# A change to a kernel

A Trainium2 kernel in Tile for eight cores. Each change is traced through the code before it is run; then its result is given, and at the end why.

## The inputs

From the reference program:

~~~python
D_MODEL = 1024
BATCH = 1
SEQ = 2048
DEPTH = 1
D_MIX = 2 * D_MODEL
D_SSD = D_MIX // 2
SSD_HEAD_DIM = 64
SSD_HEADS = D_SSD // SSD_HEAD_DIM
SSD_GROUPS = 2
HEADS_PER_GROUP = SSD_HEADS // SSD_GROUPS
D_STATE = 128
SSD_CONV = 4
CHUNK = 128
D_XBC = D_SSD + 2 * SSD_GROUPS * D_STATE
D_CF = D_MIX - D_SSD
CF_KERNEL = 31
D_FF = 4 * D_MODEL
D_IN_PROJ = D_SSD + D_XBC + SSD_HEADS + 2 * D_CF
EPS = 1e-5
kernel_name = "hymba_style_ssd_conformer_hybrid"
_first_inputs = setup_float32
_narrow_inputs = setup_float32
~~~

The reference program's inputs, by name, type and shape, before any split over the cores:

~~~text
x: bfloat16 [1, 2048, 1024]
c: bfloat16 [1, 1024]
w_ada: bfloat16 [1, 1024, 6144]
b_ada: bfloat16 [1, 6144]
norm_mix_w: bfloat16 [1, 1024]
w_in: bfloat16 [1, 1024, 4624]
conv_ssd_w: bfloat16 [1, 4, 1536]
conv_ssd_b: bfloat16 [1, 1536]
dt_bias: bfloat16 [1, 16]
a_log: bfloat16 [1, 16]
d_skip: bfloat16 [1, 16]
ssd_norm_w: bfloat16 [1, 1024]
conv_cf_w: bfloat16 [1, 31, 1024]
conv_cf_b: bfloat16 [1, 1024]
cf_ln_w: bfloat16 [1, 1024]
cf_ln_b: bfloat16 [1, 1024]
w_out: bfloat16 [1, 2048, 1024]
norm_mlp_w: bfloat16 [1, 1024]
w_mlp1: bfloat16 [1, 1024, 4096]
w_mlp2: bfloat16 [1, 4096, 1024]
norm_final_w: bfloat16 [1024]
~~~

## The kernel

This version passes the check below. Parts that the changes do not touch are left out, as marked.

~~~python
import contextlib
import random
import concourse.bass as bass
import concourse.tile as tile
from concourse import mybir
from concourse.kernels.custom_comms.operand import get_peer_info
from concourse.libnrt import ArmIdentity
F32 = mybir.dt.float32
BF = mybir.dt.bfloat16
AF = mybir.ActivationFunctionType
OP = mybir.AluOpType
AX = mybir.AxisListType
P = 128
D = 1024
KB = 8
T = 256
HALO = 4
UH = 32
UE = T + UH
TE = T + HALO
SEQ = 2048
DFF = 4096
NH = 16
EPS = 1e-5
GROUPS = [list(range(8))]
C_Z, C_XBC, C_DT, C_A, C_B, C_END = 0, 1024, 2560, 2576, 3600, 4624
def input_shard_spec():
    ax = ("core_a", "core_b", "hbm")
    return {
        "w_ada": (None, ax, None),
        "c": (None, ax),
    }
class Arena:
    def __init__(self, pool, limit):
        self.pool, self.limit, self.specs, self.off = pool, limit, {}, {}
    def want(self, name, shape, dtype, t0, t1, at=None):
        n = 1
        for s in shape[1:]:
            n *= s
        size = (n * mybir.dt.size(dtype) + 31) // 32 * 32
        self.specs[name] = (shape, dtype, t0, t1, size, at)
# ... lines 42 to 71 left out
    def __call__(self, name):
        shape, dtype, _, _, _, _ = self.specs[name]
        return self.pool.tile(list(shape), dtype, name=name, tag=name, offset=self.off[name])
def kernel(tc, ins, outs):
# ... lines 76 to 78 left out
    V, S, G, PE, SY = nc.vector, nc.scalar, nc.gpsimd, nc.tensor, nc.sync
    with (
        tc.tile_pool(name="big", bufs=1) as big,
# ... lines 82 to 84 left out
        tc.tile_pool(name="dram", bufs=1, space=bass.MemoryType.DRAM) as dram,
        contextlib.ExitStack() as stack,
    ):
        stack.enter_context(tc.manual_schedule(engines={mybir.EngineType.SP, mybir.EngineType.Pool, mybir.EngineType.DVE,
                                                       mybir.EngineType.Activation, mybir.EngineType.PE}))
        A = Arena(big, 207 * 1024)
        W = A.want
# ... lines 92 to 142 left out
        W("hT", [P, KB, TE], BF, 10, 84)
        W("dtv", [16, T], F32, 12, 24)
        W("la", [16, T], F32, 12, 24)
        W("acs", [16, T], F32, 12, 24)
        W("wst", [16, T], F32, 12, 24)
        W("onesr", [16, T], F32, 0, 24)
        W("acs3", [80, T], BF, 0, 62)
        W("midb", [16, T], BF, 12, 24)
        W("dgd", [16, 16], F32, 12, 24)
        W("acsr", [16, T], F32, 12, 24)
        W("selc", [80, 16], BF, 0, 62)
        W("tokp", [P, 6, 16], F32, 12, 62)
# ... lines 155 to 222 left out
        def ps(pool, shape, dtype=F32):
            tag = {id(pmm): "mm", id(pr): "r", id(pt): "t"}[id(pool)]
            tp_n[0] += 1
            return pool.tile(list(shape), dtype, tag=tag, name=f"{tag}{tp_n[0]}")
        SYNC = mybir.DependencyInfo(mybir.DependencyClass.Sync, mybir.DependencyReason.DATA)
        bulk_q = []
        def bulk(dst, src):
            ins_ = SY.dma_start(out=dst, in_=src)
            if len(bulk_q) >= 3:
                tc.add_manual_dep(ins_.ins, bulk_q[-3].ins.name, SYNC, reason="paced load")
            bulk_q.append(ins_)
            return ins_
        identf = A("identf")
        G.memset(identf[:], 0.0)
        G.affine_select(out=identf[:], in_=identf[:], compare_op=OP.not_equal, fill=1.0,
                        base=0, pattern=[[-1, P]], channel_multiplier=1)
        @contextlib.contextmanager
        def exchange(dst):
            with tc.collective(replica_groups=GROUPS, shared_outs=[dst], sems=1) as cc:
                def send(src, **kw):
                    inc = cc.remote_dma_broadcast_einops(dst, src, remote_sem=cc.sems[0], **kw)
                    cc.wait_inc(cc.sems[0], inc, acquire=[dst])
                yield send
        def mod_partial(wt, nblk):
            pm = ps(pt, [P, nblk])
            for j in range(nblk):
                PE.matmul(pm[:, j:j + 1], lhsT=wt[:, j * P:(j + 1) * P], rhs=cab[:, 0:1], start=True, stop=True)
            return pm
        mr0 = A("mr0")
        first_exchange = contextlib.ExitStack()
        send = first_exchange.enter_context(exchange(mr0[:, 0:8, :]))
        identb = A("identb")
        V.tensor_copy(identb[:], identf[:])
        smallf = A("smallf")
        V.memset(smallf[:, 0:4], 1.0)
        halom = A("halom")
        G.memset(halom[:], 1.0)
        G.memset(halom[:, 0:1], 0.0)
        mhalf = A("mhalf")
        G.memset(mhalf[:], -0.5)
        zero = A("zero")
        G.memset(zero[:], 0.0)
        epsc = A("epsc")
        G.memset(epsc[:], EPS)
        onesb = A("onesb")
        for j, v in enumerate((1.0, 1.0 / 512, 1.0 / D)):
            G.memset(onesb[:, j:j + 1], v)
        onesr = A("onesr")
        G.memset(onesr[:], 1.0)
        acs3 = A("acs3")
        G.memset(acs3[:], 0.0)
        selc = A("selc")
        G.memset(selc[:], 0.0)
        for base in (0, -32, -64):
            G.affine_select(out=selc[:], in_=selc[:], compare_op=OP.not_equal, fill=1.0,
                            base=base, pattern=[[-1, 16]], channel_multiplier=1)
        sel16 = A("sel16")
        V.tensor_reduce(out=sel16[:], in_=identf[:].rearrange("p (r q) -> p q r", q=16), axis=AX.X, op=OP.add)
        trim = A("trim")
        G.memset(trim[:], 1.0)
        G.affine_select(out=trim[:], in_=trim[:], compare_op=OP.is_ge, fill=0.0,
                        base=0, pattern=[[1, P]], channel_multiplier=-1)
        m32 = A("m32")
        G.memset(m32[:], 0.0)
        for base in (0, -32, -64, -96):
            G.affine_select(out=m32[:], in_=m32[:], compare_op=OP.not_equal, fill=0.5,
                            base=base, pattern=[[-1, 32]], channel_multiplier=1)
        ca, cin = A("ca"), A("cin")
        SY.dma_start(out=cin[:], in_=ins["c"].rearrange("o k -> k o"), allow_slow_non_contiguous=True)
        pid_s = nc.sync.partition_id()
        pid_v = nc.vector.partition_id()
        wada0, wada1 = A("wada0"), A("wada1")
        for q in range(2):
            S.dma_start(out=wada0[:, q * 1024:(q + 1) * 1024], in_=ins["w_ada"][0, :, q * 1024:(q + 1) * 1024])
        prow, prowb, prow2 = A("prow"), A("prowb"), A("prow2")
        r0 = 0
        PO = {}
        prm = []
        for nm, cnt in (("b_ada", 48), ("norm_mix_w", 8), ("norm_mlp_w", 8), ("conv_ssd_b", 12),
                        ("ssd_norm_w", 8), ("conv_cf_b", 8), ("cf_ln_w", 8), ("cf_ln_b", 8)):
            prm.append((nm, r0, cnt))
            PO[nm] = r0
            r0 += cnt
        def load_prm(eng, lst):
            for nm, r, cnt in lst:
                dst = prow[r:r + cnt, :] if r < 56 else prowb[r - 56:r - 56 + cnt, :]
                eng.dma_start(out=dst, in_=ins[nm][0, :].rearrange("(b p) -> b p", p=P))
        warm = A("warm")
        V.memset(warm[:], 0.0)
        S.activation(out=warm[:], in_=warm[:], func=AF.Exp)
        S.activation(out=ca[:, 0:1], in_=cin[:], func=AF.Tanh, scale=0.5)
        xt = A("xt")
        xh = A("xh")
        for t in range(2):
            SY.dma_start(out=xt[:, t, :], in_=x[0, bass.ds(pid_s * T + t * P, P), :])
        SY.dma_start(out=xh[:], in_=x[0, bass.ds((pid_s * T + (SEQ - HALO)) % SEQ, HALO), :])
        hml = A("hml")
        V.tensor_copy(hml[:], halom[:, bass.ds(pid_v, 1)])
        ccr = A("ccr")
        V.memset(ccr[0:1, :], 0.0)
        wxbc, wglu, wz = A("wxbc"), A("wglu"), A("wz")
        w3 = w_in[0].rearrange("(kb p) c -> p kb c", p=P)
        SY.dma_start(out=wxbc[:, :, 1536:1552], in_=w3[:, :, C_DT:C_A])
        hd, hdb = A("hd"), A("hdb")
        load_prm(SY, prm[0:2])
        SY.dma_start(out=prow2[:], in_=ins["conv_ssd_w"][0].rearrange("k (b p) -> (k b) p", p=P))
        V.tensor_scalar(out=ca[:, 1:2], in0=ca[:, 0:1], scalar1=0.5, scalar2=0.5, op0=OP.mult, op1=OP.add)
        cab = A("cab")
        V.tensor_tensor(out=cab[:, 0:1], in0=ca[:, 1:2], in1=cin[:], op=OP.mult)
        params = A("params")
        scw = A("scw")
        mod = A("mod")
        def warm_pe(n, cols, pool=pmm):
            pw = ps(pool, [P, 512])
            for _ in range(n):
                PE.matmul(pw[:, 0:cols], lhsT=wada0[:, 0:P], rhs=wada0[:, 0:cols], start=True, stop=True)
        def mod_finish(nblk, mr, lo):
            V.tensor_reduce(out=mod[:, lo:lo + nblk], in_=mr[:].rearrange("p r j -> p j r"), axis=AX.X, op=OP.add)
        mp0 = A("mp0")
        ms_copy = S.copy(mp0[:], mod_partial(wada0, 16)[:])
        warm_pe(3, 512)
        send(mp0[:], repeat="R p f -> S p R f")
        first_exchange.close()
        for j, nm in enumerate(("dt_bias", "a_log")):
            SY.dma_start(out=hdb[:, j:j + 1], in_=ins[nm][0, :].rearrange("(h o) -> h o", o=1),
                         allow_slow_non_contiguous=True)
        load_prm(SY, prm[2:4])
        first = bulk(wxbc[:, :, 1024:1280], w3[:, :, C_XBC + 1024:C_XBC + 1280])
        tc.add_manual_dep(first.ins, ms_copy.ins.name, SYNC, reason="behind the first exchange")
        bulk(wxbc[:, :, 1280:1536], w3[:, :, C_XBC + 1280:C_XBC + 1536])
        load_prm(SY, prm[4:8])
        for q in range(4):
            bulk(wxbc[:, :, q * 256:(q + 1) * 256], w3[:, :, C_XBC + q * 256:C_XBC + (q + 1) * 256])
            if q == 1:
                SY.dma_start(out=ccr[1:32, :], in_=ins["conv_cf_w"][0])
        for q in range(2):
            bulk(wada1[:, q * 2048:(q + 1) * 2048], ins["w_ada"][0, :, 2048 + q * 2048:4096 + q * 2048])
        ud = [dram.tile([n * P, UE], BF, name=f"ud{b}") for b, n in enumerate((4, 2, 2))]
        for u, n in zip(ud, (4, 2, 2)):
            SY.dma_start(out=u[:].rearrange("(i p) n -> p i n", p=P)[:, :, 0:UH], in_=zero[:, 0:n, :])
        dskip, dskipb = A("dskip"), A("dskipb")
        for hh in range(2):
            SY.dma_start(
                out=dskipb[hh * 64:(hh + 1) * 64, :],
                in_=ins["d_skip"][0, :].rearrange("(b h) -> h b", h=2)[hh:hh + 1, :].broadcast_to([64, 8]),
                allow_slow_non_contiguous=True)
        for q in range(4):
            for b, c0 in ((1, C_B), (0, C_A)):
                bulk(wglu[:, :, b * D + q * 256:b * D + (q + 1) * 256], w3[:, :, c0 + q * 256:c0 + (q + 1) * 256])
        for q in range(4):
            bulk(wz[:, :, q * 256:(q + 1) * 256], w3[:, :, q * 256:(q + 1) * 256])
        wo = [A("wo0"), A("wo1")]
        wov = ins["w_out"][0].rearrange("(kb p) c -> p kb c", p=P)
        def load_wo(i):
            for q in range(4):
                bulk(wo[i][:, 2 * q:2 * q + 2, :], wov[:, 8 * i + 2 * q:8 * i + 2 * q + 2, :])
        for q in (1, 0):
            load_wo(q)
        xs, xsh = A("xs"), A("xsh")
        sqj = A("sqj")
        ss = smallf
        def rstd_cols(dst, src, n, p=P):
            V.tensor_scalar(out=dst, in0=src, scalar1=EPS, scalar2=None, op0=OP.add)
            G.tensor_tensor(out=dst, in0=dst, in1=mhalf[0:p, 0:n], op=OP.pow)
        V.scalar_tensor_tensor(out=sqj[:], in0=xt[:, 0, :], scalar=1.0 / D, in1=xt[:, 0, :], op0=OP.mult, op1=OP.mult,
                               accum_out=ss[:, 0:1])
        S.activation(out=xs[:, 1, 0:512], in_=xt[:, 1, 0:512], func=AF.Square, scale=1.0 / 32, accum_out=ss[:, 1:2])
        rstd_cols(ss[:, 4:5], ss[:, 0:1], 1)
        V.scalar_tensor_tensor(out=sqj[:, 512:D], in0=xt[:, 1, 512:D], scalar=1.0 / D, in1=xt[:, 1, 512:D],
                               op0=OP.mult, op1=OP.mult, accum_out=ss[:, 3:4])
        S.activation(out=xsh[:], in_=xh[:], func=AF.Square, scale=1.0 / 32, accum_out=ss[0:HALO, 2:3])
        warm_pe(1, 512)
        pp = ps(pr, [P, 56], BF)
        PE.transpose(pp[:], prow[:], identb[0:56, 0:56])
        V.tensor_copy(params[:, 0:56], pp[:])
        V.tensor_copy(mr0[:, 8, :], pp[:, 0:16])
        pp2 = ps(pr, [P, 48], BF)
        PE.transpose(pp2[:], prow2[:], identb[0:48, 0:48])
        V.scalar_tensor_tensor(out=ss[:, 5:6], in0=ss[:, 1:2], scalar=EPS, in1=ss[:, 3:4], op0=OP.add, op1=OP.add)
        G.tensor_tensor(out=ss[:, 5:6], in0=ss[:, 5:6], in1=mhalf[:, 0:1], op=OP.pow)
        V.tensor_scalar(out=xs[:, 0, :], in0=xt[:, 0, :], scalar1=ss[:, 4:5], scalar2=None, op0=OP.mult)
        V.tensor_scalar(out=ss[0:HALO, 6:7], in0=ss[0:HALO, 2:3], scalar1=EPS, scalar2=None, op0=OP.add)
        G.tensor_tensor(out=ss[0:HALO, 6:7], in0=ss[0:HALO, 6:7], in1=mhalf[0:HALO, 0:1], op=OP.pow)
        G.tensor_tensor(out=ss[0:HALO, 6:7], in0=ss[0:HALO, 6:7], in1=hml[0:HALO, :], op=OP.mult)
        V.tensor_scalar(out=xs[:, 1, :], in0=xt[:, 1, :], scalar1=ss[:, 5:6], scalar2=None, op0=OP.mult)
        warm_pe(10, 128)
        KA, KV = (0, 1, 3, 6), (2, 4, 5, 7)
        pxs = [ps(pmm, [P, 4, T], BF) for _ in range(2)]
        pxh = ps(pr, [P, KB, HALO], BF)
        def x_view(k):
            return pxs[0][:, KA.index(k), :] if k in KA else pxs[1][:, KV.index(k), :]
        def x_cols(k, t):
            cs = slice(k * P, (k + 1) * P)
            if t < 0:
                PE.transpose(pxh[:, k, :], xsh[:, cs], identb[0:HALO, 0:HALO])
            else:
                PE.transpose(x_view(k)[:, t * P:(t + 1) * P], xs[:, t, cs], identb[:])
        for k in range(KB):
            x_cols(k, 0)
        for k in range(KB):
            x_cols(k, 1)
        mod_finish(16, mr0, 0)
        amlp, hm, hhf = A("amlp"), A("hm"), A("hhf")
        V.scalar_tensor_tensor(out=mod[:, 8:16], in0=mod[:, 8:16], scalar=1.0,
                               in1=params[:, PO["norm_mix_w"]:PO["norm_mix_w"] + 8], op0=OP.add, op1=OP.mult)
        V.tensor_scalar(out=hm[:, 0:8], in0=mod[:, 0:8], scalar1=hml[:], scalar2=None, op0=OP.mult)
        hT = A("hT")
        V.tensor_scalar(out=xsh[:], in0=xh[:], scalar1=ss[0:HALO, 6:7], scalar2=None, op0=OP.mult)
        for k in range(KB):
            x_cols(k, -1)
        warm_pe(1, 256, pr)
        def halo_cols():
            for j, (op, by) in enumerate(((OP.mult, mod[:, 8:16]), (OP.add, hm[:, 0:8]))):
                V.tensor_tensor(out=(hT if j else hhf)[:, :, 0:HALO], in0=(hhf if j else pxh)[:],
                                in1=by.unsqueeze(2).broadcast_to([P, KB, HALO]), op=op)
        halo_cols()
        for k in KA:
            S.activation(out=hT[:, k, HALO:TE], in_=x_view(k), func=AF.Identity, scale=mod[:, 8 + k:9 + k],
                         bias=mod[:, k:k + 1])
        V.tensor_copy(scw[:], pp2[:])
        dgx = A("dgx")
        PEM = [8, 9, 10, 11, 0, 2, 4, 6, 7]
        scm = scw[:].rearrange("p (k m) -> p m k", m=12)
        for i, m in enumerate(PEM):
            G.tensor_tensor(out=dgx[:, 4 * i:4 * i + 4, :], in0=identb[:].unsqueeze(1).broadcast_to([P, 4, P]),
                            in1=scm[:, m, :].unsqueeze(2).broadcast_to([P, 4, P]), op=OP.mult)
        for k in KV:
            V.tensor_scalar(out=hT[:, k, HALO:TE], in0=x_view(k), scalar1=mod[:, 8 + k:9 + k], scalar2=mod[:, k:k + 1],
                            op0=OP.mult, op1=OP.add)
        V.tensor_copy(hd[:, 0:2], hdb[:])
        S.activation(out=hd[:, 2:3], in_=hd[:, 1:2], func=AF.Exp)
        pdt = ps(pt, [16, T])
        xorder = [8, 9, 10, 11, 1, 0, 3, 2, 5, 4, 6, 7]
        pa2 = [ps(pmm, [P, 260]) for _ in range(2)]
        for k in range(KB):
            for j in range(2):
                m = xorder[j]
                PE.matmul(pa2[j][:], lhsT=wxbc[:, k, m * P:(m + 1) * P], rhs=hT[:, k, :],
                          start=(k == 0), stop=(k == KB - 1))
        xbT, xbS = A("xbT"), A("xbS")
        cb0 = PO["conv_ssd_b"]
        tokp = A("tokp")
        cva = [A("cva0"), A("cva1")]
        def xbc_proj(m, pa=None):
            if pa is None:
                pa = ps(pmm, [P, 260])
                for k in range(KB):
                    PE.matmul(pa[:], lhsT=wxbc[:, k, m * P:(m + 1) * P], rhs=hT[:, k, :],
                              start=(k == 0), stop=(k == KB - 1))
            if m not in PEM:
                cv = cva[m // 2 % 2]
                V.tensor_scalar(out=cv[:], in0=pa[:, 1:1 + T], scalar1=scw[:, m:m + 1], scalar2=None, op0=OP.mult)
                for k in range(1, 4):
                    V.scalar_tensor_tensor(out=cv[:], in0=pa[:, 1 + k:1 + k + T], scalar=scw[:, k * 12 + m:k * 12 + m + 1],
                                           in1=cv[:], op0=OP.mult, op1=OP.add)
                S.activation(out=xbS[:, m, :], in_=cv[:], func=AF.Silu, bias=params[:, cb0 + m:cb0 + m + 1])
            elif m % 2:
                S.copy(xbT[:, m, :], pa[:])
            else:
                V.tensor_copy(xbT[:, m, :], pa[:])
        for j in range(2):
            xbc_proj(xorder[j], pa2[j])
        for k in range(KB):
            PE.matmul(pdt[:], lhsT=wxbc[:, k, 1536:1552], rhs=hT[:, k, HALO:TE], start=(k == 0), stop=(k == KB - 1))
        dtv, la, acs, wst = (A(n) for n in ("dtv", "la", "acs", "wst"))
        S.activation(out=dtv[:], in_=pdt[:], func=AF.Softplus, bias=hd[:, 0:1])
        V.tensor_scalar(out=la[:], in0=dtv[:], scalar1=hd[:, 2:3], scalar2=-1.0, op0=OP.mult, op1=OP.mult)
        V.tensor_tensor_scan(out=acs[:], data0=onesr[:], data1=la[:], initial=0.0, op0=OP.mult, op1=OP.add)
        acsr, mid = A("acsr"), A("midb")
        Dt, dgd = A("Dt"), A("dgd")
        S.activation(out=wst[:], in_=acs[:], func=AF.Exp, scale=-1.0, bias=acs[:, T - 1:T])
        V.tensor_scalar(out=dgd[:], in0=identf[0:16, 0:16], scalar1=acs[:, T - 1:T], scalar2=None, op0=OP.mult)
        V.tensor_copy(acs3[0:16, :], acs[:])
        V.tensor_tensor(out=acsr[:], in0=acs[:], in1=acs3[0:16, :], op=OP.subtract)
        V.tensor_tensor(out=wst[:], in0=wst[:], in1=dtv[:], op=OP.mult)
        V.tensor_copy(acs3[32:48, :], acsr[:])
        V.tensor_copy(mid[:], acsr[:])
        V.tensor_tensor(out=acs3[64:80, :], in0=acsr[:], in1=mid[:], op=OP.subtract)
        pid_a = nc.scalar.partition_id()
        def xbc_conv(m):
            if m not in PEM:
                return
            pc = ps(pr, [P, T])
            for k in range(4):
                PE.matmul(pc[:], lhsT=dgx[:, PEM.index(m) * 4 + k, :], rhs=xbT[:, m, 1 + k:1 + k + T],
                          start=(k == 0), stop=(k == 3))
            S.activation(out=xbS[:, m, :], in_=pc[:], func=AF.Silu, bias=params[:, cb0 + m:cb0 + m + 1])
        def dt_rows():
            pD = ps(pt, [P, 16])
            PE.matmul(pD[:], lhsT=onesr[:, 0:P], rhs=dgd[:], start=True, stop=True)
            S.activation(out=Dt[:], in_=pD[:], func=AF.Exp)
            ptk = ps(pr, [P, 6, 16])
            for j, src in enumerate((acs, dtv, wst)):
                for t in range(2):
                    PE.transpose(ptk[:, 2 * j + t, :], src[:, t * P:(t + 1) * P], identf[0:16, 0:16])
            V.tensor_scalar(out=tokp[:, 0:2, :], in0=ptk[:, 0:2, :], scalar1=-1.0, scalar2=None, op0=OP.mult)
            V.tensor_copy(tokp[:, 2:6, :], ptk[:, 2:6, :])
        cw = A("cw")
        cwq = cw[:].rearrange("p (b q g) -> p b q g", q=4, g=8)
        def cw_copies():
            pcw = ps(pt, [P, 8, 32], BF)
            for b in range(8):
                PE.transpose(pcw[:, b, :], ccr[:, b * P:(b + 1) * P], identb[0:32, 0:32])
            for s in range(4):
                for q in range(4):
                    src = pcw[32 * q:32 * q + 32].rearrange("p b (g s) -> p b g s", s=4)[:, :, :, s]
                    S.copy(cwq[32 * s:32 * s + 32, :, q, :], src)
        cfw = A("cfw")
        def cfw_build(lo, hi):
            for h in range(lo, hi):
                G.tensor_tensor(out=cfw[:, h * 16:(h + 1) * 16, :],
                                in0=m32[:].unsqueeze(1).broadcast_to([P, 16, 32]),
                                in1=cw[:, h * 16:(h + 1) * 16].unsqueeze(2).broadcast_to([P, 16, 32]), op=OP.mult)
        for n_, m in enumerate(xorder):
            if n_ >= 2:
                xbc_proj(m)
            if n_ == 6:
                cw_copies()
            if n_ == 3:
                dt_rows()
                pp3 = ps(pr, [P, 52], BF)
                PE.transpose(pp3[:], prowb[:], identb[0:52, 0:52])
                V.tensor_copy(params[:, 56:108], pp3[:])
            if n_ >= 4:
                xbc_conv(xorder[n_ - 4])
        mp1, mr1 = A("mp1"), A("mr1")
        with exchange(mr1[:, 0:8, :]) as send:
            cfw_build(0, 8)
            V.tensor_copy(mp1[:], mod_partial(wada1, 32)[:])
            V.tensor_copy(mr1[:, 8, :], params[:, 16:48])
            send(mp1[:], repeat="R p f -> S p R f")
        for m in xorder[8:]:
            xbc_conv(m)
        V.tensor_copy(dskip[:], dskipb[:])
        cbm = A("cbm")
        btok = A("btok")
        pbt = ps(pt, [P, 4, P], BF)
        for g in range(2):
            for t in range(2):
                PE.transpose(pbt[:, 2 * g + t, :], xbS[:, 8 + g, t * P:(t + 1) * P], identb[:])
        V.tensor_copy(btok[:].rearrange("p g t n -> p (g t) n"), pbt[:])
        xdt, xw = A("xdt"), A("xw")
        pay, rcv = A("pay"), A("rcv")
        V.tensor_copy(pay[:, :, P:P + 4].bitcast(F32), Dt[:].rearrange("p (b h) -> p b h", h=2))
        pxts = []
        for t in range(2):
            pxt = ps(pmm, [P, D], BF)
            for b in range(8):
                PE.transpose(pxt[:, b * P:(b + 1) * P], xbS[:, b, t * P:(t + 1) * P], identb[:])
            pxts.append(pxt)
        def xscaled(dst, t, j):
            V.tensor_tensor(out=dst[:, t, :].rearrange("p (h d) -> p h d", d=64),
                            in0=pxts[t][:].rearrange("p (h d) -> p h d", d=64),
                            in1=tokp[:, j + t, :].unsqueeze(2).broadcast_to([P, 16, 64]), op=OP.mult)
        for t in range(2):
            xscaled(xw, t, 4)
        E, EA = A("E"), A("EA")
        segs = [A("seg0"), A("seg1")]
        y1 = A("y1")
        def e_rows(hp):
            pR = ps(pr, [P, 2, T])
            for j in range(2):
                h = 2 * hp + j
                PE.matmul(pR[:, j, :], lhsT=selc[:, h:h + 1].broadcast_to([80, P]), rhs=acs3[:], start=True, stop=True)
            sg = segs[hp % 2]
            for j in range(2):
                h = 2 * hp + j
                for t in range(2):
                    V.tensor_scalar(out=sg[:, j, t, :], in0=pR[:, j, t * P:(t + 1) * P],
                                    scalar1=tokp[:, t, h:h + 1], scalar2=0.0, op0=OP.add, op1=OP.min)
            return pR
        def e_exps(hp, pR):
            S.activation(out=EA[:, 2 * hp:2 * hp + 2, :], in_=pR[:], func=AF.Exp)
            for j in range(2):
                h = 2 * hp + j
                S.activation(out=E[:, h, P:T], in_=pR[:, j, P:T], func=AF.Exp, bias=tokp[:, 0, h:h + 1])
            S.activation(out=E[:, 2 * hp:2 * hp + 2, :].rearrange("p h (b l) -> p h b l", l=P)[:, :, 0:3:2, :],
                         in_=segs[hp % 2][:], func=AF.Exp)
        def y_weights(hp):
            g = hp // 4
            V.tensor_tensor(out=E[:, 2 * hp:2 * hp + 2, :], in0=E[:, 2 * hp:2 * hp + 2, :],
                            in1=cbm[:, g:g + 1, :].broadcast_to([P, 2, 384]), op=OP.mult)
        def y_diag(hp):
            py = ps(pt, [P, T])
            for j in range(2):
                h = 2 * hp + j
                rows = slice(64 * j, 64 * j + 64)
                PE.matmul(py[rows, :], lhsT=xdt[:, 0, h * 64:(h + 1) * 64], rhs=E[:, h, 0:T],
                          start=True, stop=False)
                PE.matmul(py[rows, P:T], lhsT=xdt[:, 1, h * 64:(h + 1) * 64], rhs=E[:, h, T:384],
                          start=False, stop=True)
            V.scalar_tensor_tensor(out=y1[:, hp, :], in0=xbS[:, hp, :], scalar=dskip[:, hp:hp + 1],
                                   in1=py[:], op0=OP.mult, op1=OP.add)
        uT = A("uT")
        ths = [A("th0"), A("th1")]
        U4 = A("U4")
        w1 = {}
        w1v = ins["w_mlp1"][0].rearrange("(kb p) c -> p kb c", p=P)
        def load_w1(idx):
            for i in idx:
                w1[i] = A(f"w1_{i}")
                for h in range(2):
                    bulk(w1[i][:, 4 * h:4 * h + 4, :], w1v[:, 4 * h:4 * h + 4, i * 512:(i + 1) * 512])
        def u4_write(b, lo, hi):
            SY.dma_start(out=ud[b][:].rearrange("(i p) n -> p i n", p=P)[:, :, UH:UE], in_=uT[:, lo:hi, :])
            for arm in tc.SwitchCoreId([mybir.EngineType.Pool], n=512):
                chip = [ArmIdentity(k, n=512) for k in range(arm - arm % 8, arm - arm % 8 + 8)]
                by_rank = {a.logical % 8: a for a in chip}
                rank = arm.logical % 8
                if rank < 7:
                    to = get_peer_info(arm.pa, by_rank[rank + 1].pa)
                    hc.remote_dma_fused([bass.RemoteDMATransfer(
                        dma_engine_mask=to.peer_dma_mask,
                        pieces=[([bass.Src(uT[:, i, T - UH:T])],
                                 [bass.Dst(ud[b][(i - lo) * P:(i - lo + 1) * P, 0:UH], rid=to.peer_routing_id,
                                           pnc=to.peer_pid, write_sem=hc.sems[b].sem)]) for i in range(lo, hi)])])
                if rank:
                    hc.wait_inc(hc.sems[b], get_peer_info(by_rank[rank - 1].pa, arm.pa).peer_dma_mask.bit_count(),
                                acquire=[ud[b][:, 0:UH]])
        def u4_load(b, lo, hi):
            src = ud[b][:].rearrange("(g c) n -> c g n", c=32)
            for s in range(4):
                SY.dma_start(out=U4[32 * s:32 * s + 32, 4 * lo:4 * hi, :], in_=src[:, :, s + 1:s + 285])
        def ssd_scan():
            pre, hs = A("pre"), A("hs")
            G.memset(pre[:, 0, :], 0.0)
            dec = rcv[:, :, P:P + 4].bitcast(F32)
            G.tensor_copy(hs[:, 1, :], rcv[:, 0, 0:P])
            for j in range(1, 7):
                nxt = hs[:, j + 1, :]
                G.tensor_tensor(out=nxt.rearrange("p (h c) -> p h c", h=2), in0=hs[:, j, :].rearrange("p (h c) -> p h c", h=2),
                                in1=dec[:, j, :].unsqueeze(2).broadcast_to([P, 2, 64]), op=OP.mult)
                G.tensor_tensor(out=nxt, in0=nxt, in1=rcv[:, j, 0:P], op=OP.add)
            G.tensor_copy(pre[:, 1:8, :], hs[:, 1:8, :])
            inc = hc.remote_dma_broadcast_einops(hin[:], pre[:], remote_sem=hc.sems[3], rearrange="R p S f -> S p R f")
            hc.wait_inc(hc.sems[3], inc, acquire=[hin[:]])
        def glu_mm(i):
            pa = ps(pmm, [P, T])
            pb = ps(pmm, [P, T])
            for k in range(KB):
                PE.matmul(pb[:], lhsT=wglu[:, k, D + i * P:D + (i + 1) * P], rhs=hT[:, k, HALO:TE],
                          start=(k == 0), stop=(k == KB - 1))
            for k in range(KB):
                PE.matmul(pa[:], lhsT=wglu[:, k, i * P:(i + 1) * P], rhs=hT[:, k, HALO:TE],
                          start=(k == 0), stop=(k == KB - 1))
            return pa, pb
        for t in range(2):
            xscaled(xdt, t, 2)
        gmb = A("gmb")
        pR = e_rows(0)
        pab = glu_mm(0)
        with exchange(rcv[:]) as send:
            cfw_build(8, 10)
            for g in range(2):
                pS = ps(pr if g else pt, [P, 512])
                for t in range(2):
                    PE.matmul(pS[:], lhsT=btok[:, g, t, :], rhs=xw[:, t, g * 512:(g + 1) * 512],
                              start=(t == 0), stop=(t == 1))
                S.copy(pay[:, 4 * g:4 * g + 4, 0:P], pS[:].rearrange("p (b c) -> p b c", c=P))
            send(pay[:], rearrange="R p S f -> S p R f")
        cfw_build(10, 16)
        for g in range(2):
            pcb = ps(pt, [P, 384])
            Bt, Ct = xbS[:, 8 + g, :], xbS[:, 10 + g, :]
            PE.matmul(pcb[:, 0:T], lhsT=Bt[:, 0:P], rhs=Ct[:], start=True, stop=True)
            PE.matmul(pcb[:, T:384], lhsT=Bt[:, P:T], rhs=Ct[:, P:T], start=True, stop=True)
            V.tensor_tensor(out=cbm[:, g, 0:P], in0=pcb[:, 0:P], in1=trim[:], op=OP.mult)
            V.tensor_copy(cbm[:, g, P:T], pcb[:, P:T])
            V.tensor_tensor(out=cbm[:, g, T:384], in0=pcb[:, T:384], in1=trim[:], op=OP.mult)
        e_exps(0, pR)
        hin = A("hin")
        halo = contextlib.ExitStack()
        hc = halo.enter_context(tc.collective(replica_groups=GROUPS, shared_outs=[hin[:], *(u[:] for u in ud)], sems=4))
        for i in range(8):
            if i:
                pab = glu_mm(i)
            pa, pb = pab
            th = ths[i % 2]
            S.activation(out=th[:], in_=pb[:], func=AF.Tanh, scale=0.5)
            if i < 7:
                pR = e_rows(i + 1)
            V.scalar_tensor_tensor(out=uT[:, i, :], in0=th[:], scalar=1.0, in1=pa[:], op0=OP.add, op1=OP.mult)
            if i < 7:
                e_exps(i + 1, pR)
            if i == 3:
                u4_write(0, 0, 4)
            if i == 5:
                u4_write(1, 4, 6)
                u4_load(0, 0, 4)
            if i == 7:
                u4_write(2, 6, 8)
                u4_load(1, 4, 6)
                u4_load(2, 6, 8)
                halo.close()
                load_w1(range(0, 3))
            y_weights(i)
            if i == 2:
                ssd_scan()
            if i == 1:
                mod_finish(32, mr1, 16)
                V.scalar_tensor_tensor(out=amlp[:], in0=mod[:, 32:40], scalar=1.0,
                                       in1=params[:, PO["norm_mlp_w"]:PO["norm_mlp_w"] + 8], op0=OP.add, op1=OP.mult)
                V.tensor_copy(gmb[:], mod[:])
            if i >= 2:
                y_diag(i - 2)
        for hp in range(8):
            g = hp // 4
            G.tensor_tensor(out=EA[:, 2 * hp:2 * hp + 2, :], in0=EA[:, 2 * hp:2 * hp + 2, :],
                            in1=xbS[:, 10 + g:11 + g, :].broadcast_to([P, 2, T]), op=OP.mult)
        load_w1(range(3, 7))
        gmix, gmlp, wf = A("gmix"), A("gmlp"), A("wf")
        def gate_row(j):
            dst, col = ((gmix, 16), (gmlp, 40))[j // 2]
            half = j % 2
            pg = ps(pr, [P, 512])
            for b in range(4):
                bb = half * 4 + b
                PE.matmul(pg[:, b * P:(b + 1) * P],
                          lhsT=gmb[:, col + bb:col + bb + 1].broadcast_to([P, P]), rhs=identb[:],
                          start=True, stop=True)
            S.copy(dst[:, half * 512:(half + 1) * 512], pg[:])
        sz, uu = A("sz"), A("uu")
        ccb = PO["conv_cf_b"]
        def z_block(i):
            pz = ps(pmm, [P, T])
            for k in range(KB):
                PE.matmul(pz[:], lhsT=wz[:, k, i * P:(i + 1) * P], rhs=hT[:, k, HALO:TE],
                          start=(k == 0), stop=(k == KB - 1))
            S.activation(out=sz[:, i, :], in_=pz[:], func=AF.Silu)
        def cf_block(i):
            pc = ps(pmm, [P, T])
            for g in range(8):
                for q in range(4):
                    PE.matmul(pc[32 * q:32 * q + 32, :], lhsT=cfw[:, (i * 4 + q) * 8 + g, :],
                              rhs=U4[:, i * 4 + q, 4 * g:4 * g + T], start=(g == 0), stop=(g == 7))
            S.activation(out=uu[:, i, 0, :], in_=pc[:], func=AF.Identity, bias=params[:, ccb + i:ccb + i + 1])
            V.tensor_tensor(out=uu[:, i, 1, :], in0=uu[:, i, 0, :], in1=uu[:, i, 0, :], op=OP.mult)
        yg, ysq, rstdy, yo = A("yg"), A("ysq"), A("rstdy"), A("yo")
        sn = PO["ssd_norm_w"]
        yc, ycb, ucb = A("ycol"), A("ycb"), A("ucb")
        def y_off(hp):
            py = ps(pr, [P, T])
            for j in range(2):
                h = 2 * hp + j
                PE.matmul(py[64 * j:64 * j + 64, :], lhsT=hin[:, hp, 64 * j:64 * j + 64], rhs=EA[:, h, :],
                          start=True, stop=True)
            V.tensor_tensor(out=y1[:, hp, :], in0=y1[:, hp, :], in1=py[:], op=OP.add)
            G.tensor_tensor(out=yg[:, hp, :], in0=y1[:, hp, :], in1=sz[:, hp, :], op=OP.mult)
        def y_square(hp):
            V.tensor_tensor(out=ysq[:, hp:hp + 4, :], in0=yg[:, hp:hp + 4, :], in1=yg[:, hp:hp + 4, :], op=OP.mult)
        def y_stats(g):
            pyc = ps(pt, [P, 2])
            for t in range(2):
                for i in range(4):
                    PE.matmul(pyc[:, t:t + 1], lhsT=ysq[:, 4 * g + i, t * P:(t + 1) * P],
                              rhs=onesb[:, 1:2], start=(i == 0), stop=(i == 3))
            c0 = 4 * g
            V.tensor_scalar(out=yc[:, c0:c0 + 2], in0=pyc[:], scalar1=EPS, scalar2=None, op0=OP.add)
            G.tensor_tensor(out=ycb[:, 2 * g:2 * g + 2], in0=yc[:, c0:c0 + 2], in1=mhalf[:, 0:2], op=OP.pow)
        def y_out(g):
            c0 = 4 * g
            pyb = ps(pt, [P, T])
            for t in range(2):
                PE.matmul(pyb[:, t * P:(t + 1) * P], lhsT=ycb[:, 2 * g + t:2 * g + t + 1].broadcast_to([P, P]),
                          rhs=identb[:], start=True, stop=True)
            S.copy(rstdy[:, g, :], pyb[:])
            for i in range(4 * g, 4 * g + 4):
                V.scalar_tensor_tensor(out=yo[:, i, :], in0=yg[:, i, :], scalar=params[:, sn + i:sn + i + 1],
                                       in1=rstdy[:, g, :], op0=OP.mult, op1=OP.mult)
        uc = A("ucol")
        mean, rstdu = A("mean"), A("rstdu")
        ut, uo = A("ut"), A("uo")
        lw, lb = PO["cf_ln_w"], PO["cf_ln_b"]
        def u_stats():
            pst = ps(pt, [P, 4])
            for t in range(2):
                for j in range(2):
                    for i in range(8):
                        PE.matmul(pst[:, 2 * j + t:2 * j + t + 1], lhsT=uu[:, i, j, t * P:(t + 1) * P],
                                  rhs=onesb[:, 2:3], start=(i == 0), stop=(i == 7))
            V.tensor_copy(uc[:, 0:4], pst[:])
            V.tensor_tensor(out=uc[:, 4:6], in0=uc[:, 0:2], in1=uc[:, 0:2], op=OP.mult)
            V.tensor_tensor(out=uc[:, 6:8], in0=uc[:, 2:4], in1=uc[:, 4:6], op=OP.subtract)
            V.tensor_scalar(out=uc[:, 6:8], in0=uc[:, 6:8], scalar1=0.0, scalar2=EPS, op0=OP.max, op1=OP.add)
            V.tensor_copy(ucb[:, 0:2], uc[:, 0:2])
            G.tensor_tensor(out=ucb[:, 2:4], in0=uc[:, 6:8], in1=mhalf[:, 0:2], op=OP.pow)
        def u_rows():
            pbc = ps(pt, [P, 2, T])
            for j in range(2):
                for t in range(2):
                    c0 = 2 * j + t
                    PE.matmul(pbc[:, j, t * P:(t + 1) * P], lhsT=ucb[:, c0:c0 + 1].broadcast_to([P, P]), rhs=identb[:],
                              start=True, stop=True)
            V.tensor_copy(mean[:], pbc[:, 0, :])
            S.copy(rstdu[:], pbc[:, 1, :])
        def u_out(i):
            V.tensor_tensor(out=ut[:, i:i + 2, :], in0=uu[:, i:i + 2, 0, :],
                            in1=mean[:].unsqueeze(1).broadcast_to([P, 2, T]), op=OP.subtract)
            V.tensor_tensor(out=ut[:, i:i + 2, :], in0=ut[:, i:i + 2, :],
                            in1=rstdu[:].unsqueeze(1).broadcast_to([P, 2, T]), op=OP.mult)
            for j in (i, i + 1):
                S.activation(out=uo[:, j, :], in_=ut[:, j, :], func=AF.Silu, scale=params[:, lw + j:lw + j + 1],
                             bias=params[:, lb + j:lb + j + 1])
        for j in range(4):
            gate_row(j)
        y_diag(6)
        z_block(0)
        y_diag(7)
        for i in range(8):
            cf_block(i)
        SY.dma_start(out=wf[:], in_=ins["norm_final_w"].rearrange("(o d) -> o d", o=1).broadcast_to([P, D]))
        y_off(0)
        z_block(1)
        u_stats()
        y_off(1)
        z_block(2)
        y_off(2)
        u_rows()
        xr = A("xr")
        for i in range(3, 7):
            u_out(2 * i - 6)
            z_block(i)
            y_off(i)
            if i == 4:
                for t in range(2):
                    S.dma_start(out=xr[:, t, :], in_=x[0, bass.ds(pid_a * T + t * P, P), :])
            if i == 5:
                y_square(0)
        z_block(7)
        S.preload_act_table(AF.Sqrt)
        y_stats(0)
        y_off(7)
        load_w1(range(7, 8))
        acc = {}
        for t in range(2):
            for n in range(2):
                acc[t, n] = ps(pmm, [P, 512])
        def wout(t, n, half, lo=0, hi=8):
            src = uo if half else yo
            for kb in range(lo, hi):
                PE.matmul(acc[t, n][:], lhsT=src[:, kb, t * P:(t + 1) * P],
                          rhs=wo[half][:, kb, n * 512:(n + 1) * 512], start=(half == 1 and kb == 0),
                          stop=(half == 0 and kb == 7))
# ... lines 866 to 879 left out
        def load_w2(idx):
            for i in idx:
                w2[i] = A(f"w2_{i}")
                for h in range(2):
                    bulk(w2[i][:, 2 * h:2 * h + 2, :], w2v[:, i * 4 + 2 * h:i * 4 + 2 * h + 2, :])
# ... lines 885 to 887 left out
        FS = 12
        def mlp1(f, ts):
            pf = ps(pmm, [P, ts.stop - ts.start])
            for k in range(KB):
                PE.matmul(pf[:], lhsT=w1[f // 4][:, k, (f % 4) * P:(f % 4 + 1) * P], rhs=h2T[:, k, ts],
                          start=(k == 0), stop=(k == KB - 1))
            S.activation(out=hr[:, f % 4, ts], in_=pf[:], func=AF.Relu)
            V.tensor_tensor(out=hff[:, f, ts], in0=hr[:, f % 4, ts], in1=hr[:, f % 4, ts], op=OP.mult)
        def x2_add(t, n):
            cs = slice(n * 512, (n + 1) * 512)
            V.tensor_tensor(out=x2[:, t, cs], in0=acc[t, n][:], in1=gmix[:, cs], op=OP.mult)
            V.tensor_tensor(out=x2[:, t, cs], in0=x2[:, t, cs], in1=xr[:, t, cs], op=OP.add)
        def x2_sq(t, n):
            cs = slice(n * 512, (n + 1) * 512)
            S.activation(out=sqj2[:, cs], in_=x2[:, t, cs], func=AF.Square, scale=1.0 / 32,
                         accum_out=ss[:, 24 + 2 * t + n:25 + 2 * t + n])
        def x2_norm(t):
            V.tensor_tensor(out=ss[:, 8 + t:9 + t], in0=ss[:, 24 + 2 * t:25 + 2 * t], in1=ss[:, 25 + 2 * t:26 + 2 * t], op=OP.add)
            S.activation(out=ss[:, 10 + t:11 + t], in_=ss[:, 8 + t:9 + t], func=AF.Sqrt, bias=epsc[:, 0:1])
            V.reciprocal(out=ss[:, 10 + t:11 + t], in_=ss[:, 10 + t:11 + t])
            V.tensor_scalar(out=xs2[:, t, :], in0=x2[:, t, :], scalar1=ss[:, 10 + t:11 + t], scalar2=None, op0=OP.mult)
# ... lines 909 to 963 left out
        def gate_w2(eng, k):
            wk = w2[k // 4][:, k % 4, :]
            eng.tensor_tensor(out=wk, in0=wk, in1=gmlp[:], op=OP.mult)
# ... lines 967 to 969 left out
        G.tensor_copy(x2hl[:, 0, :], x2b[2][:])
        G.tensor_tensor(out=x2hl[:, 1, :], in0=x2b[2][:], in1=x2hl[:, 0, :], op=OP.subtract)
        for f in range(FS, 32):
            mlp1(f, slice(0, T))
# ... lines 974 to 995 left out
        def mm_half(n):
            a2 = ps(pmm, [P, 512])
            cs = slice(n * 512, (n + 1) * 512)
            for k in range(32):
                PE.matmul(a2[:], lhsT=hff[:, k, 0:P], rhs=w2[k // 4][:, k % 4, cs],
                          start=(k == 0), stop=(k == 31))
            return a2
        def add_half(n, a2):
            cs = slice(n * 512, (n + 1) * 512)
            V.tensor_tensor(out=mo[:, cs], in0=a2[:], in1=x2[:, 0, cs], op=OP.add)
            S.activation(out=sqj2[:, cs], in_=mo[:, cs], func=AF.Square, scale=1.0 / 32, accum_out=ss[:, 16 + n:17 + n])
        def mm_part(u, k0, k1, a3):
            t0, nt, nq = pieces[u]
            nc_ = D // nq
            if u == 2 and k0 == 0:
                for i in range(2):
                    PE.matmul(a3[:], lhsT=identb[:], rhs=x2hl[:, i, :], start=(i == 0), stop=False)
            for k in range(k0, k1):
                for q in range(nq):
                    PE.matmul(a3[nt * q:nt * q + nt, :], lhsT=hff[:, k, P + t0:P + t0 + nt],
                              rhs=w2[k // 4][:, k % 4, nc_ * q:nc_ * q + nc_], start=(k == 0 and u < 2), stop=(k == 31))
        def add_part(u, a3):
            nq = pieces[u][2]
            src = a3
            if u < 2:
                src = mo1[u]
                V.tensor_tensor(out=src[:], in0=a3[:], in1=x2b[u][:], op=OP.add)
            S.activation(out=sqj2[:, 0:D // nq], in_=src[:], func=AF.Square, scale=1.0 / 32,
                         accum_out=ss[:, 32 + u:33 + u])
            return src
        def sum_part(u, src):
            nq = pieces[u][2]
            pq = ps(pt, [P, 1])
            PE.matmul(pq[:], lhsT=swp[nq][:], rhs=ss[:, 32 + u:33 + u], start=True, stop=True)
            S.activation(out=ss[:, 36 + u:37 + u], in_=pq[:], func=AF.Sqrt, bias=epsc[:, 0:1])
            V.reciprocal(out=ss[:, 36 + u:37 + u], in_=ss[:, 36 + u:37 + u])
            V.scalar_tensor_tensor(out=ob1[u][:], in0=src[:], scalar=ss[:, 36 + u:37 + u], in1=wfq[nq][:],
                                   op0=OP.mult, op1=OP.mult)
        ov = out[0].rearrange("(r t p) d -> t p r d", t=2, p=P)
        def store_p():
            SY.dma_start(out=ov[0, :, 0, :], in_=ob[:])
            for r0, r1 in ((0, 4), (4, 7)):
                SY.dma_start(out=ov[0, :, r0 + 1:r1 + 1, :], in_=oall0[:, r0:r1, :])
        def part_slots(u, r):
            _, nt, nq = pieces[u]
            nc_ = D // nq
            return [(ob1[u][nt * q:nt * q + nt, :], oal1[u][:, r, nc_ * q:nc_ * q + nc_]) for q in range(nq)]
        def store_part(u):
            t0, nt, nq = pieces[u]
            od = out[0].rearrange("(r t p) d -> t p r d", t=2, p=P)[1, t0:t0 + nt]
            def own(q):
                (S if u == 2 else SY).dma_start(out=od[:, 0, D // nq * q:D // nq * (q + 1)], in_=ob1[u][nt * q:nt * q + nt, :])
            for q in range(nq - (u == 1)):
                own(q)
            SY.dma_start(out=od[:, 1:8, :], in_=oal1[u][:])
            if u == 1:
                own(nq - 1)
        SP, ACT = mybir.EngineType.SP, mybir.EngineType.Activation
# ... lines 1054 to 1057 left out
        V.tensor_tensor(out=ss[:, 21:22], in0=ss[:, 16:17], in1=ss[:, 17:18], op=OP.add)
        S.activation(out=ss[:, 22:23], in_=ss[:, 21:22], func=AF.Sqrt, bias=epsc[:, 0:1])
        V.reciprocal(out=ss[:, 22:23], in_=ss[:, 22:23])
        V.scalar_tensor_tensor(out=ob[:], in0=mo[:], scalar=ss[:, 22:23], in1=wf[:], op0=OP.mult, op1=OP.mult)
# ... lines 1062 to 1073 left out
~~~

## The check

Each version is built for the chip and then run in the instruction-level simulator with its race detector on. The run must end, and the outputs must be finite and agree with the reference within bounds. A version can fail by a data race, a semaphore race, a deadlock, NaN or inf, wrong values, a read of memory that it has not written, or a refusal by the build. The simulator fills memory that was never written with NaN and refuses most reads of bytes that still belong to an earlier tile. Tile gives a tile its slot at its first write; tiles of one tag take their slots in the order in which the code first writes them, while other ready work may be reordered; a deadlock over slots is found when the kernel is built.

## Change 1, to the kernel above

~~~diff
--- before.py
+++ after.py
@@ -373,11 +373,11 @@
             bulk(wz[:, :, q * 256:(q + 1) * 256], w3[:, :, q * 256:(q + 1) * 256])
         wo = [A("wo0"), A("wo1")]
         wov = ins["w_out"][0].rearrange("(kb p) c -> p kb c", p=P)
-        def load_wo(i):
-            for q in range(4):
+        def load_wo(i, qs):
+            for q in qs:
                 bulk(wo[i][:, 2 * q:2 * q + 2, :], wov[:, 8 * i + 2 * q:8 * i + 2 * q + 2, :])
-        for q in (1, 0):
-            load_wo(q)
+        load_wo(1, range(4))
+        load_wo(0, range(2))
         xs, xsh = A("xs"), A("xsh")
         sqj = A("sqj")
         ss = smallf
@@ -492,12 +492,6 @@
         Dt, dgd = A("Dt"), A("dgd")
         S.activation(out=wst[:], in_=acs[:], func=AF.Exp, scale=-1.0, bias=acs[:, T - 1:T])
         V.tensor_scalar(out=dgd[:], in0=identf[0:16, 0:16], scalar1=acs[:, T - 1:T], scalar2=None, op0=OP.mult)
-        V.tensor_copy(acs3[0:16, :], acs[:])
-        V.tensor_tensor(out=acsr[:], in0=acs[:], in1=acs3[0:16, :], op=OP.subtract)
-        V.tensor_tensor(out=wst[:], in0=wst[:], in1=dtv[:], op=OP.mult)
-        V.tensor_copy(acs3[32:48, :], acsr[:])
-        V.tensor_copy(mid[:], acsr[:])
-        V.tensor_tensor(out=acs3[64:80, :], in0=acsr[:], in1=mid[:], op=OP.subtract)
         pid_a = nc.scalar.partition_id()
         def xbc_conv(m):
             if m not in PEM:
@@ -507,6 +501,14 @@
                 PE.matmul(pc[:], lhsT=dgx[:, PEM.index(m) * 4 + k, :], rhs=xbT[:, m, 1 + k:1 + k + T],
                           start=(k == 0), stop=(k == 3))
             S.activation(out=xbS[:, m, :], in_=pc[:], func=AF.Silu, bias=params[:, cb0 + m:cb0 + m + 1])
+        for m in xorder[2:4]:
+            xbc_proj(m)
+        V.tensor_copy(acs3[0:16, :], acs[:])
+        V.tensor_tensor(out=acsr[:], in0=acs[:], in1=acs3[0:16, :], op=OP.subtract)
+        V.tensor_tensor(out=wst[:], in0=wst[:], in1=dtv[:], op=OP.mult)
+        V.tensor_copy(acs3[32:48, :], acsr[:])
+        V.tensor_copy(mid[:], acsr[:])
+        V.tensor_tensor(out=acs3[64:80, :], in0=acsr[:], in1=mid[:], op=OP.subtract)
         def dt_rows():
             pD = ps(pt, [P, 16])
             PE.matmul(pD[:], lhsT=onesr[:, 0:P], rhs=dgd[:], start=True, stop=True)
@@ -534,15 +536,16 @@
                                 in0=m32[:].unsqueeze(1).broadcast_to([P, 16, 32]),
                                 in1=cw[:, h * 16:(h + 1) * 16].unsqueeze(2).broadcast_to([P, 16, 32]), op=OP.mult)
         for n_, m in enumerate(xorder):
-            if n_ >= 2:
-                xbc_proj(m)
-            if n_ == 6:
-                cw_copies()
-            if n_ == 3:
-                dt_rows()
+            if n_ == 4:
                 pp3 = ps(pr, [P, 52], BF)
                 PE.transpose(pp3[:], prowb[:], identb[0:52, 0:52])
                 V.tensor_copy(params[:, 56:108], pp3[:])
+            if n_ >= 4:
+                xbc_proj(m)
+            if n_ == 7:
+                cw_copies()
+            if n_ == 5:
+                dt_rows()
             if n_ >= 4:
                 xbc_conv(xorder[n_ - 4])
         mp1, mr1 = A("mp1"), A("mr1")
@@ -714,6 +717,7 @@
                 u4_load(1, 4, 6)
                 u4_load(2, 6, 8)
                 halo.close()
+                load_wo(0, range(2, 4))
                 load_w1(range(0, 3))
             y_weights(i)
             if i == 2:
~~~

### Trace

1. The diff, hunk by hunk.
 - Hunk 1: `load_wo(i, qs)` takes a piece list. `wo1` keeps all four pieces and `wo0` gets pieces 0 and 1. SY queue, `bulk_q`.
 - Hunks 2 and 3: six Vector instructions that fill `acs3`, `acsr`, `wst` and `mid` move below the new loop `for m in xorder[2:4]: xbc_proj(m)`. Buffers: `xbT`, tag "mm".
 - Hunk 4: the main loop. `pp3` and its copy to `params[:, 56:108]` move to the head of trip 4, `xbc_proj` runs from `n_ >= 4`, `cw_copies` moves from 6 to 7, `dt_rows` from 3 to 5. Tags "r" and "t".
 - Hunk 5: `load_wo(0, range(2, 4))` after `halo.close()` and before `load_w1(range(0, 3))`.

2. Coverage of the `wo0` pieces. Piece q writes `wo[i][:, 2 * q:2 * q + 2, :]` from rows `8 * i + 2 * q`. Early: q = 0, 1 fill kb 0..3. Late: q = 2, 3 fill kb 4..7. Together they cover 0..7 once, with the same source rows as before. `wo1` gets 0..7 at the early place. The reader is `wout`, which takes `wo[half][:, kb, ...]`; it is defined after the loop over i, so every call follows hunk 5. The RAW dependency on the late DMAs is therefore recorded. No read of unwritten bytes here.

3. Does splitting the write of `wo0` disturb its slot? `A("wo0")` is called once and its first write is still in the early code, so the whole tile takes its offset there. Pieces 2 and 3 later write into a tile that still has accessors ahead (`wout`), so it is not released between. Closed by the single `wo = [A("wo0"), A("wo1")]`.

4. Pacing. `bulk` makes each load wait for `bulk_q[-3]`. Late piece 2 waits on the third from last early load: the early tail is `wo1` q2, q3, `wo0` q0, q1, so `bulk_q[-3]` is `wo1` q3. Piece 3 waits on `wo0` q0, and the first `w1_0` half on `wo0` q1. All are earlier on SY and none of them depends on a later instruction. The list never holds a forward edge.

5. Could SY now block something? The late loads sit behind `u4_write` and `u4_load`, which wait for halos. The late loads wait on no tile release that is not already granted and on no other engine's later work. `load_w1` comes after as before, and its waits on releases are unchanged. PE needs `wo0` only at `wout`, long after `cf_block`. The load is issued after `halo.close()`, outside the collective, and it adds nothing to `hc.sems`. No cycle from this hunk.

6. The new loop, by hand. `xorder = [8, 9, 10, 11, 1, 0, 3, 2, 5, 4, 6, 7]`, so `xorder[2:4]` is 10, 11. Both are in `PEM`. m = 10: eight matmuls into a fresh `pmm` tile, then `V.tensor_copy(xbT[:, 10, :], pa[:])`. m = 11: eight matmuls, `S.copy(xbT[:, 11, :], pa[:])`. Neither reads `params`. In the old order these were trips 2 and 3, so the "mm" order stays 8, 9, 10, 11, 1, 0, ... Trip 4 onward takes the rest: 1, 0, 3, 2, 5, 4, 6, 7. Twelve projections, each once.

7. Can the V reordering stall PE? `pmm` slots for 10 and 11 may wait for `pa2[0]` (V copy of 8) and `pa2[1]` (S copy of 9); both are issued before. On V the copy of 10 now precedes the six moved instructions and depends only on PE. On S the copy of 11 follows the softplus and the `wst` Exp, which need `pdt` (PE, earlier) and the V scan (earlier). PE's matmuls for 11 do not need the moved chain. The chain's inputs are `acs` (scan, earlier) and `wst` (Exp on S, earlier). No loop.

8. Order inside the moved six is unchanged: `acs3[0:16]` before `acsr`, `acsr` before `acs3[32:48]` and `mid`, then `acs3[64:80]`. The Trainium skill warns that the Vector engine's in-order flow does not make a same-engine read-after-write safe without a wait; Tile records those accesses and emits the waits, and it also guards inputs in different quadrants. Here each two-input instruction has both SBUF inputs at partition 0. The readers are `dt_rows` (`wst`) and `e_rows` (`acs3`), both later.

9. `params` columns. Offsets: `b_ada` 0, `norm_mix_w` 48, `norm_mlp_w` 56, `conv_ssd_b` 64, so `cb0` = 64 and the bias comes from `params[:, 56:108]`, written by the `pp3` copy. First reader: `xbc_proj(1)` in trip 4, whose Silu has `bias=params[:, 65:66]`. Is the copy earlier? In trip 4 the `pp3` block was placed above `xbc_proj(m)`, so yes. `xbc_conv(8)` follows too. Had the block stayed below `xbc_proj`, the bias would have been read unwritten.

10. `dt_rows` in trip 5. Names it needs: `onesr`, `dgd`, `acs`, `dtv`, `wst`, `identf`, all written. `Dt` and `tokp` are read first by the copy into `pay` and by `xscaled`, both after the loop. The function is defined before the loop. `pD` follows `pdt` in tag "t", and `pcw` follows `pD` in trip 7, the same order as before. `pdt` was read by the softplus.

11. Tag "r" order is now `pp3`, `pc`(8), `ptk`, `pc`(9), `pc`(10), ... Each is written by PE and read by one V or S instruction group placed right after it; none is held across another. With any number of buffers the next writer waits only on an earlier reader. `pc`(8) needs `xbT[:, 8, :]`, copied before the loop.

12. Arena lifetimes. `dtv`, `acs`, `wst`, `dgd` and `onesr` end at 24, and their last read moved behind trip 4, which first writes `cva0` and `xbS`. Could either overlay these bytes? That needs a start after 24. The declarations of `xbS` and `cva0` are left out. `tokp` is declared `12, 62` although `dt_rows` writes it, so stage 12 evidently covers this projection phase. A start after 24 for tiles written in the same loop is not shown, so no fault can rest on it.

13. `cw_copies` in trip 7. `ccr` was loaded earlier, and `cw` is first read in `cfw_build(0, 8)` after the loop. Trip 6's `cva1` write preceded `cw_copies` already in the old order, and trip 7 projects m = 2, which is in `PEM` and touches no new tile. The late read of `ccr` passes no new first write.

14. Weighing. Space is unchanged, no new operand or instruction type appears, and values are the same. The riskiest new access is the `params` bias of `xbc_proj(1)`, closed by `V.tensor_copy(params[:, 56:108], pp3[:])` standing above it in trip 4. The one residue is the unseen lifetimes of `xbS` and `cva0` against the tiles ending at 24; a clash that closes a cycle of waits would show as a deadlock. The forecast is a pass.

Verdict before the run: it passes the check (chance of passing: 87 in 100).

### Result

The version passed the check.

## Why change 1 passed

A near version read memory that it had not written, or went out of bounds:

~~~text
concourse.bass_interp.WorkerFailure: Worker process crashed during simulation: 1 (exit code 1), 2 (exit code 1), 3 (exit code 1), 4 (exit code 1), 5 (exit code 1), 6 (exit code 1), 7 (exit code 1), 8 (exit code 1)
Worker 1 raised RuntimeError: Attempt to read data for sbuf tensor params_209 (id: 39) accessed memory that's uninitialized
(The other workers' errors are in this exception's `raised`, and on stderr.)
~~~

From that version to this one:

~~~diff
--- before.py
+++ after.py
@@ -374,9 +374,9 @@
         wo = [A("wo0"), A("wo1")]
         wov = ins["w_out"][0].rearrange("(kb p) c -> p kb c", p=P)
-        def load_wo(i):
-            for q in range(4):
+        def load_wo(i, qs):
+            for q in qs:
                 bulk(wo[i][:, 2 * q:2 * q + 2, :], wov[:, 8 * i + 2 * q:8 * i + 2 * q + 2, :])
-        for q in (1, 0):
-            load_wo(q)
+        load_wo(1, range(4))
+        load_wo(0, range(2))
         xs, xsh = A("xs"), A("xsh")
         sqj = A("sqj")
@@ -537,4 +537,8 @@
                                 in1=cw[:, h * 16:(h + 1) * 16].unsqueeze(2).broadcast_to([P, 16, 32]), op=OP.mult)
         for n_, m in enumerate(xorder):
+            if n_ == 4:
+                pp3 = ps(pr, [P, 52], BF)
+                PE.transpose(pp3[:], prowb[:], identb[0:52, 0:52])
+                V.tensor_copy(params[:, 56:108], pp3[:])
             if n_ >= 4:
                 xbc_proj(m)
@@ -543,7 +547,4 @@
             if n_ == 5:
                 dt_rows()
-                pp3 = ps(pr, [P, 52], BF)
-                PE.transpose(pp3[:], prowb[:], identb[0:52, 0:52])
-                V.tensor_copy(params[:, 56:108], pp3[:])
             if n_ >= 4:
                 xbc_conv(xorder[n_ - 4])
@@ -717,4 +718,5 @@
                 u4_load(2, 6, 8)
                 halo.close()
+                load_wo(0, range(2, 4))
                 load_w1(range(0, 3))
             y_weights(i)
~~~

It could most easily have broken at the first read of `params` columns from 56 up. `cb0` is 48 + 8 + 8 = 64, so in trip 4 `xbc_proj(1)` runs a Silu with bias column 65, and `xbc_conv(8)` then reads column 72. Their only writer is `V.tensor_copy(params[:, 56:108], pp3[:])`. In this version it stands under `if n_ == 4:` above `xbc_proj(m)`, so Tile sees the write first and orders both reads after it.

The near version kept that copy in trip 5, below `dt_rows()`, so both trip 4 reads came earlier in the code than any write. Its message, a read of `params_209` that is "uninitialized", fits. It names the tensor, not the instruction; the Silu of `xbc_proj(1)` is the likely one. The kernel before the change was safe because the copy stood in trip 3.

The rule comes from the code and the message: for Tile to order a read after the write that fills its bytes, that write must stand earlier in code order, because a dependency runs only from earlier accesses.

The split load of `wo0` also holds: pieces 0, 1 and then 2, 3 fill kb 0 to 7 once, before any `wout` call.

On a chip. No chip run of this version is shown, and a pass in the simulator leaves that open.

The trace in hindsight. No step that the verdict rests on is false. One clause of step 5 is: it says that `u4_write` and `u4_load` wait for halos. `hc.wait_inc` only declares that a semaphore will gain a count and holds no engine, and the SY write in `u4_write` fills columns `UH:UE`, outside the acquired `ud[b][:, 0:UH]`. Of these two, on SY only `u4_load`, which reads those halo columns, waits for the count; the late loads still stand behind it on SY, so the conclusion holds. Step 7 also leaves `dtv` out of the moved chain's inputs; the softplus writes it earlier. Step 9 decided it: it recounted `cb0` as 64, found the first reader in trip 4 with column 65, and said that with the block below `xbc_proj` "the bias would have been read unwritten", which the near version's message bears out. Step 12 rested on left-out declarations of `xbS` and `cva0`; the pass settles that no deadlock from a clash with the tiles ending at 24 arises in the build. Step 14's remark that a clash "would show as a deadlock" is a guess, not run. Steps 2 to 5 close the `wo0` split from printed lines, the pacing targets included.

To carry over. When loop trips are regrouped and a one-time parameter load moves with them, find the earliest trip that reads any of its columns, biases included, and check that the write stands above that read in code order.
